# A change to a kernel

A Trainium2 kernel in raw Bass. Each change is traced through the code before it is run; then its result is given, and at the end why.

## The inputs

From the reference program:

~~~python
D_MODEL = 1024
BATCH = 1
SEQ = 512
DEPTH = 1
DEC_BATCH = 1
DEC_SEQ = 32
PAST_LEN = 512
CHUNK = 64
N_HEADS = 16
Q_LORA = 256
KV_LORA = 128
NOPE_DIM = 64
ROPE_DIM = 32
V_DIM = 64
QK_DIM = NOPE_DIM + ROPE_DIM
ROPE_THETA = 10000.0
Q_BLOCK = 128
LRU_WIDTH = D_MODEL
LRU_BLOCKS = 8
LRU_BLOCK_W = LRU_WIDTH // LRU_BLOCKS
LRU_CONV_W = 4
RG_C = 8.0
D_FF = 2816
FFN_CONV_W = 3
EPS = 1e-6
N_IN = Q_LORA + KV_LORA + ROPE_DIM + LRU_WIDTH + 2 * D_MODEL
IN_SPLITS = (Q_LORA,
             Q_LORA + KV_LORA,
             Q_LORA + KV_LORA + ROPE_DIM,
             Q_LORA + KV_LORA + ROPE_DIM + LRU_WIDTH,
             Q_LORA + KV_LORA + ROPE_DIM + LRU_WIDTH + D_MODEL)
kernel_name = 'hybrid_mla_rglru_convffn_stream_step'
~~~

The reference program's inputs, by name, type and shape:

~~~text
x_prompt: float32 [1, 512, 1024]
x_sample: float32 [1, 32, 1024]
cache_kv_latent: float32 [1, 1, 512, 128]
cache_k_rope: float32 [1, 1, 512, 32]
state_lru_h: float32 [1, 1, 1024]
state_lru_conv: float32 [1, 1, 3, 1024]
state_ffn_conv: float32 [1, 1, 2, 5632]
g_mix_norm: float32 [1, 1024]
w_in: float32 [1, 1024, 3488]
g_q_a: float32 [1, 256]
w_q_b: float32 [1, 256, 1536]
g_kv_a: float32 [1, 128]
w_kv_b: float32 [1, 128, 2048]
g_qn: float32 [1, 64]
g_qr: float32 [1, 32]
g_kn: float32 [1, 64]
g_kr: float32 [1, 32]
lru_conv_w: float32 [1, 4, 1024]
lru_conv_b: float32 [1, 1024]
w_rg: float32 [1, 8, 128, 128]
b_rg: float32 [1, 1024]
w_ig: float32 [1, 8, 128, 128]
b_ig: float32 [1, 1024]
lru_lambda: float32 [1, 1024]
w_out: float32 [1, 1024, 1024]
g_ffn_norm: float32 [1, 1024]
w_up: float32 [1, 1024, 5632]
ffn_conv_w: float32 [1, 3, 5632]
ffn_conv_b: float32 [1, 5632]
w_down: float32 [1, 2816, 1024]
~~~

## The kernel

This version passes the check below. Parts that the changes do not touch are left out, as marked.

~~~python
import numpy as np
import concourse.bass as bass
from concourse import mybir
from concourse.alu_op_type import AluOpType as ALU
F32 = mybir.dt.float32
F32R = mybir.dt.float32r
I32 = mybir.dt.int32
ACT = mybir.ActivationFunctionType
X = mybir.AxisListType.X
P = 128
D = 1024
KD = D // P
SEQ, DEC, PAST = 512, 32, 512
CHUNK = 64
NH, NOPE, ROPE, VD = 16, 64, 32, 64
# ... lines 16 to 20 left out
KF = FF // P
LAT = QL + KVL + ROPE
EPS = 1e-6
# ... lines 24 to 34 stand in the diff
NT = SEQ // P
TOK = [(i * P, 0, P) for i in range(NT)] + [(S0, LASTP, DEC)]
NTT = len(TOK)
V_GMIX, V_CW, V_CB, V_BR, V_BI, V_LAM, V_H0, V_CS, V_GFF, V_GQA = 0, 8, 40, 48, 56, 64, 72, 80, 104, 112
V_N = V_GQA + NQ
F_W, F_B, F_S = V_N, V_N + 3 * 44, V_N + 4 * 44
NU = 2 * KF
V_ALL = V_N + 6 * NU
FIRST = [("A", 0), ("B", 0)] + [("U", n) for n in range(KD)] + [("A", 1), ("B", 1)]
NF = len(FIRST)
COLUMNS = {"U": LAT, "A": LAT + D, "B": LAT + 2 * D}
I_LAT, I_IN = 0, 4
I_G = I_IN + NF
# ... lines 48 to 62 left out
class Count:
    def __init__(self, sem):
        self.sem, self.n, self.term = sem, 0, 0
    def on(self, instruction, by=1):
        instruction.then_inc(self.sem, by)
        self.n += by
        return self.value()
# ... lines 70 to 85 left out
def layer(nc, i, c, o):
    from contextlib import ExitStack
    ctx = ExitStack()
    with ctx:
        base = 16512
        def at(name, shape, offset, dtype=F32):
            return nc.alloc_sbuf_tensor_at(name, shape, dtype, offset=base + offset)
        XB = KD * T * 4
        place = 0
        def fixed(name, shape, dtype=F32):
            nonlocal place
            n = int(np.prod(shape[1:])) * 4
            t = at(name, shape, place, dtype)
            place += -(-n // 32) * 32
            return t
# ... lines 101 to 106 left out
        vec = fixed("vec", [P, V_ALL])
# ... lines 108 to 110 left out
        xT = fixed("xT", [P, KD, T])
        rsT = fixed("rsT", [P, T])
        raw = fixed("w_raw", [P, 4, KD * P])
# ... lines 114 to 120 stand in the diff
        kt_at = place
# ... lines 122 to 127 stand in the diff
        sums = fixed("sums", [P, T])
        zone = place
        Kn, Qn, kq_at = [], [], []
        for s in range(2):
            kq_at.append(place)
# ... lines 133 to 139 left out
        rot = at("rot", [P, 2, NTT, 2, ROPE], lru_at)
        v_at = place
        V = fixed("V", [P, 2, NKT, 3, VD])
        p_at = place
        Pn = fixed("Pn", [P, 3, SEQ])
# ... lines 145 to 162 stand in the diff
        vrows = at("vrows", [P, 4, P], region + D * 4)
        dgx = at("dgx", [P, NTT, P], region + D * 4 + 4 * P * 4)
        nat = at("nat", [P, NTT, LAT], qt_at)
        past = at("past", [P, PAST // P, KVL + ROPE], kt_at + 3 * NK * 4)
        krot = at("krot", [P, 4, NTT, HR], kt_at + 2 * NK * 4)
        lsq = at("lsq", [P, NTT, KVL + ROPE], zone + NTT * QL * 4)
        mxh = at("mxh", [P, KD, T], xs, F32R)
        mxl = at("mxl", [P, KD, T], xs + XB, F32R)
        out_hi = [at("out_hi2", [P, KD * P], lru_at, F32R), at("out_hi3", [P, KD * P], v_at, F32R)]
        out_lo = [at("out_lo2", [P, KD * P], kq_at[1], F32R), at("out_lo3", [P, KD * P], wq_at, F32R)]
        assert lru_at + KD * P * 4 <= v_at and v_at + KD * P * 4 <= v1_at and kq_at[1] + KD * P * 4 <= wq_at
        assert wq_at + KD * P * 4 <= lru_at
        place = region
        x2h = fixed("x2h", [P, KD, T], F32R)
        x2l = fixed("x2l", [P, KD, T], F32R)
# ... lines 178 to 185 stand in the diff
        sq2 = at("sq2", [P, 2, T], zone)
        nrm = at("nrm", [P, 2, T], zone + 2 * T * 4)
        x2ss = at("x2ss", [P, T], zone + 6 * T * 4)
        assert zone + 7 * T * 4 <= region + 2 * XB + 2 * KF * T * 4
        place = max(att_end, ffn_end)
# ... lines 191 to 193 left out
        yT = at("yT", [P, 2, T], region + 2 * 5 * P * 4)
        assert base + place <= 229368, base + place
        PS = ctx.enter_context(nc.psum_tensor("PS", [P, 8, 512], F32))
        def th(n):
            return ths[n % 6][:, :]
        def uc(n):
            return ucs[n % 6][:, :]
        def gate(kind, m):
            return gates[:, m % 3, "AB".index(kind), :]
        def values_bank(h):
# ... lines 204 to 211 stand in the diff
            return ap.rearrange("p (a b) -> p a b", a=2)
        def score_bank(p, n):
            return PS[:, 2 + 2 * ((p + n) % 2), :]
# ... lines 215 to 220 left out
        s_lw = [sem(f"lruw{s}_in") for s in range(4)]
# ... lines 222 to 226 left out
        s_free = sem("product_evacuated")
# ... lines 228 to 237 left out
        s_tap, s_uc, s_spe, s_sp = sem("conv_first_tap"), sem("conv_ready"), sem("exp_minus_lambda"), sem("softplus_ready")
# ... lines 239 to 241 left out
        s_tail, s_cut, s_h0 = sem("conv_tail_kept"), sem("sample_decay_cleared"), sem("sample_state_set")
# ... lines 243 to 255 left out
        s_hb, s_mix, s_mh, s_ml = sem("gated_recurrence"), sem("mixed"), sem("mixed_hi"), sem("mixed_lo")
        s_x2q, s_ss2, s_x2t = sem("x2_squares"), sem("x2_squares_added"), sem("x2_sums")
        s_x2z = sem("x2_sums_cleared")
        s_gc, s_sg, s_h2, s_hh, s_hl = sem("gate_conv"), sem("gate_silu"), sem("hidden"), sem("hidden_hi"), sem("hidden_lo")
# ... lines 260 to 274 left out
        def one(t, n, *rest):
            return t[(slice(None), bass.ds(n, 1)) + rest] if not isinstance(n, int) else t[(slice(None), slice(n, n + 1)) + rest]
        @block.sync
        def _(sp):
# ... lines 279 to 301 left out
            def w_in_item(t):
                kind, n = FIRST[t - I_IN] if t < I_G else gate_of(t)
# ... lines 304 to 367 left out
            with sp.Fori(0, 2) as it:
                for r in range(12):
                    m, k0 = r // 3, KD * (r % 3)
# ... lines 371 to 384 left out
        def _(pool):
            step = Count(s_pool)
# ... lines 387 to 402 left out
            def store_latents():
# ... lines 404 to 410 left out
                nc.gpsimd.tensor_tensor(k2, krot[:, 2, :, :], krot[:, 3, :, :], ALU.add).then_inc(s_krr, 1)
# ... lines 412 to 416 left out
            def scale_rotation():
# ... lines 418 to 423 left out
                pool.wait_ge(s_pool, step.value())
            def sample_fold():
                pool.wait_ge(s_nn, NTT)
                nc.gpsimd.tensor_tensor(fold, ident[:, 0:R2], ident[:, R2:], ALU.add).then_inc(s_fold, 1)
            def rotate(q):
# ... lines 429 to 431 left out
                for n in range(2):
                    by = rope[:, :, n, :].unsqueeze(2).to_broadcast([P, NTT, 2, ROPE])
                    step.on(nc.gpsimd.tensor_tensor(rot[:, n, :, :, :], qr, by, ALU.mult))
                pool.wait_ge(s_pool, step.value())
# ... lines 436 to 442 stand in the diff
                pool.wait_ge(s_pool, step.value())
                pool.wait_ge(s_hb, p + 1)
                nc.gpsimd.tensor_tensor(h_p, h_p, o_p, ALU.add).then_inc(s_mix, 1)
# ... lines 446 to 458 stand in the diff
                lru_weights(n + 4)
            conv_tail(4)
# ... lines 461 to 479 left out
            pool.wait_ge(s_ml, KD)
            nc.gpsimd.memset(x2ss[:, :], 0.0).then_inc(s_x2z, 1)
            pool.wait_ge(s_x2z, 1)
            for m in range(KD):
# ... lines 484 to 486 left out
                nc.gpsimd.tensor_tensor(x2ss[:, :], x2ss[:, :], sq2[:, m % 2, :], ALU.add).then_inc(s_ss2, 1)
            with pool.Fori(0, NU // 4) as it:
# ... lines 489 to 499 stand in the diff
            pool.dma_start(o[9][0].rearrange("a (m p) -> (a m) p", p=P), stT[8:16, :]).then_inc(s_out, 16)
            pool.dma_start(o[5][0, 0].rearrange("j (m p) -> (j m) p", p=P), stT[16:40, :]).then_inc(s_out, 16)
# ... lines 502 to 506 left out
            for m in range(KD - 2):
                pool.wait_ge(s_yn, 2 * m + 2)
                pool.dma_start(y_p[:, :, m * P:(m + 1) * P], ynat[:, m % 2, 0:NT, :]).then_inc(s_yout[m % 2], 16)
                pool.dma_start(o[1][0][:, m * P:(m + 1) * P], ynat[0:DEC, m % 2, NT, :]).then_inc(s_yout[m % 2], 16)
# ... lines 511 to 514 left out
        def _(act):
            step = Count(s_act)
            def link(ins):
                act.wait_ge(s_act, step.on(ins))
            def split_hi(t, slot, loaded, n=KD * P):
                act.wait_ge(s_w[slot % 4], loaded)
                if not isinstance(t, int) or t >= 2:
                    act.wait_ge(s_used, t - 1)
                nc.scalar.activation(hi[:, slot % 2, 0:n], raw[:, slot % 4, 0:n], ACT.Copy).then_inc(s_hi, 1)
# ... lines 524 to 556 left out
            nc.scalar.activation(vec[:, 8:V_ALL], PS[:, 2, 8:V_ALL], ACT.Copy).then_inc(s_vec, 1)
            act.wait_ge(s_vec, 2)
            nc.scalar.activation(la_s[:, :], vec[:, V_LAM:V_LAM + KD], ACT.Exp, scale=-1.0).then_inc(s_spe, 1)
# ... lines 560 to 562 left out
            for t in range(NTT):
# ... lines 564 to 568 left out
                nc.scalar.activation(junk2[:, t, :], PS[:, 3 + t, 0:QL], ACT.Square, scale=small[:, 3, t:t + 1],
                                     accum_out=small[:, 0, t:t + 1]).then_inc(s_nat, 1)
            split_hi(I_IN + 1, I_IN + 1, 32)
            def first_tap(g, n):
                u_n = U[:, n, :]
# ... lines 574 to 591 stand in the diff
                    act.wait_ge(s_sp, 1)
                if n >= 6:
                    act.wait_ge(s_bt, n - 5)
                nc.scalar.activation(th(n), u_n, ACT.Tanh, scale=la_s[:, n:n + 1]).then_inc(s_lrut, 1)
            def lru_square(n, value):
# ... lines 597 to 601 left out
                nc.scalar.activation(a2[:, n % 3, :], U[:, n, LEAD:], ACT.Square).then_inc(s_a2, 1)
# ... lines 603 to 610 left out
            def latent_columns(t):
# ... lines 612 to 614 left out
                for a in range(NQ):
                    nc.scalar.activation(cqT[:, a, c0:c0 + n], bank[:, a * P:a * P + n], ACT.Copy, scale=vec[:, V_GQA + a:V_GQA + a + 1])
                nc.scalar.activation(latT[:, c0:c0 + n], bank[:, 2 * P:2 * P + n], ACT.Copy)
                nc.scalar.activation(KT[NOPE:QK, 0, c0:c0 + n], bank[NOPE:QK, 3 * P:3 * P + n], ACT.Copy).then_inc(s_lta, 1)
# ... lines 619 to 625 stand in the diff
                    act.wait_ge(s_m2, n + 1)
                    nc.scalar.activation(th(n), th(n), ACT.Sqrt, scale=-1.0).then_inc(s_mult, 1)
            def gate_tanh(g_n):
                nc.scalar.activation(g_n, g_n, ACT.Tanh, scale=0.5).then_inc(s_gt, 1)
# ... lines 630 to 633 left out
            def evacuate_kq(q, u, bank):
# ... lines 635 to 638 left out
                if u < 3:
                    dst = Kn[q % 2][:, 4 * u:4 * u + tiles, :, :].rearrange("p t h n -> p (t h n)")
                    nc.scalar.activation(dst, PS[:, bank, 0:tiles * P], ACT.Copy).then_inc(s_kqf, 1)
                else:
                    t0 = 2 * (u - 3)
                    dst = Qn[q % 2][:, t0:t0 + tiles, :, :].rearrange("p t h n -> p (t h n)")
                    nc.scalar.activation(dst, PS[:, bank, 0:tiles * 2 * QK], ACT.Copy).then_inc(s_kqf, 1)
# ... lines 646 to 659 left out
            def evacuate_v(q, u, bank):
# ... lines 661 to 664 left out
                dst = V[p0:, q % 2, 4 * u:4 * u + tiles, 0:3:2, :]
# ... lines 666 to 677 left out
            def exps(p, n):
# ... lines 679 to 682 left out
                if n < 8:
                    w = width(n)
                    nc.scalar.activation(Pn[:, n % 3, 0:w], bank[:, 0:w], ACT.Exp, bias=sm[:, 2:3]).then_inc(s_e, 1)
                else:
                    nc.scalar.activation(Pn[:, 2, 0:HP], bank[:, 0:HP], ACT.Exp, bias=sm[:, 2:3])
                    nc.scalar.activation(Pn[0:R2, 2, HP:HP + DEC], bank[0:R2, HP:HP + DEC], ACT.Exp, bias=sm[0:R2, 2:3]).then_inc(s_e, 1)
            def probs_columns(p, n):
# ... lines 690 to 696 left out
                nc.scalar.activation(PT[:, b, 0:w], PS[:, 6 + b, 0:w], ACT.Copy).then_inc(s_ptf, 1)
            def head_sums(p, h):
# ... lines 699 to 701 left out
                nc.scalar.activation(sums[rows(h), 0:SEQ], values_bank(h)[rows(1 - h), :], ACT.Copy).then_inc(s_sum, 1)
            def sample_parts(p):
                b = p % 2
                act.wait_ge(s_pv, 9 * p + 9)
                nc.scalar.activation(PT[:, b, SP0:SP0 + P], PS[:, 6 + b, SP0:SP0 + P], ACT.Copy).then_inc(s_es, 1)
            def mixed_hi(m):
# ... lines 708 to 714 stand in the diff
                if q == 1 and v == 0:
                    act.wait_ge(s_bt, 6)
                if v < 2:
                    last = nc.scalar.activation(KT[0:NOPE, 2 * par + 1, v * 512:(v + 1) * 512], bank[NOPE:, :], ACT.Copy,
                                                scale=gkn[NOPE:, :])
# ... lines 720 to 724 left out
            def attend(p):
                kq, following = p + 2 < NP_, p + 1 < NP_
                for n in range(9):
# ... lines 728 to 735 left out
                    if n == 0 and p == 0:
                        squares_queries(1)
                        act.wait_ge(s_free, 11)
# ... lines 739 to 839 left out
            def up_block(it, b):
                for r in range(4):
# ... lines 842 to 845 left out
                    if r % 2 == 1:
                        j = r // 2
                        act.wait_ge(s_gc, it * 4 + (4 * b + r))
                        nc.scalar.activation(uct[:, j, :], uct[:, j, :], ACT.Silu,
                                             bias=vec[:, bass.ds(it * 2 + (F_B + 2 * b + j), 1)]).then_inc(s_sg, 1)
# ... lines 851 to 871 left out
            for part in range(2):
                act.wait_ge(s_yt, last + 1 + part)
                nc.scalar.activation(ynat[:, s, 2 * part:2 * part + 2, :], PS[:, (6, 0)[part], 0:2 * P].rearrange("p (a b) -> p a b", a=2), ACT.Copy).then_inc(s_yn, 1)
            act.wait_ge(s_ysample, 1)
            act.dma_start(o[1][0][:, last * P:(last + 1) * P], ynat[0:DEC, s, NT, :]).then_inc(s_ylast, 16)
        @block.vector
        def _(dve):
            step = Count(s_dve)
            tt, ts, stt = nc.vector.tensor_tensor, nc.vector.tensor_scalar, nc.vector.scalar_tensor_tensor
            def link(ins):
                dve.wait_ge(s_dve, step.on(ins))
            def split_lo(t, slot, n=KD * P):
                dve.wait_ge(s_hi, t + 1)
                tt(lo[:, slot % 2, 0:n], raw[:, slot % 4, 0:n], hi[:, slot % 2, 0:n].bitcast(F32), ALU.subtract).then_inc(s_lo, 1)
            def output_split_lo(r):
                dve.wait_ge(s_hi, I_OUT + r + 1)
                tt(out_lo[r - 2][:, :], raw[:, (I_OUT + r) % 4, :], out_hi[r - 2][:, :].bitcast(F32), ALU.subtract).then_inc(s_lo, 1)
            def newton(y, v, t):
                link(stt(t, y, -0.5, y, ALU.mult, ALU.mult))
                link(tt(t, t, v, ALU.mult))
                link(stt(y, t, 1.5, y, ALU.add, ALU.mult))
            def rsqrt(y, v, t):
# ... lines 894 to 905 stand in the diff
                nc.vector.tensor_copy(xT[:, 4:8, c0:c0 + n], PS[:, 2 * (t % 2) + 1, :].rearrange("p (k n) -> p k n", k=4)[:, :, 0:n]).then_inc(s_xTv, 1)
            def x_lo(high, low, k, g0, count):
                dve.wait_ge(s_xh, count + k + 1)
                stt(low[:, k, :], xT[:, k, :], vec[:, g0 + k:g0 + k + 1], high[:, k, :].bitcast(F32), ALU.mult, ALU.subtract).then_inc(s_xl, 1)
# ... lines 910 to 923 left out
            nc.vector.tensor_copy(rsT[:, S0:], PS[:, 1, 0:DEC]).then_inc(s_rs, 1)
# ... lines 925 to 934 left out
            link(ts(acc, q2, 1.0 / 19, 1.0 / 17, ALU.mult, ALU.add))
            for d in (15, 13, 11, 9, 7, 5, 3, 1):
                link(tt(acc, acc, q2, ALU.mult))
                link(ts(acc, acc, 1.0 / d, None, ALU.add))
            link(tt(acc, acc, q, ALU.mult))
# ... lines 940 to 945 stand in the diff
                dve.wait_ge(s_const, 16 * 8)
                ts(bc[:, KVL + NOPE:KVL + QK], bc[:, KVL + NOPE:KVL + QK], SCALE, None, ALU.mult).then_inc(s_gqr, 1)
                link(stt(gkn[:, :], gkn[:, :], SCALE, gqn[:, :], ALU.mult, ALU.mult))
# ... lines 949 to 952 left out
            def latent_tile(t):
                rs = [small[:, 1, a * NTT + t:a * NTT + t + 1] for a in range(3)]
                ts(nat[:, t, 0:QL], nat[:, t, 0:QL], rs[0], None, ALU.mult)
                stt(nat[:, t, QL:QL + KVL], nat[:, t, QL:QL + KVL], rs[1], bc[:, 0:KVL], ALU.mult, ALU.mult)
                stt(nat[:, t, QL + KVL:], nat[:, t, QL + KVL:], rs[2], bc[:, KVL + QK:], ALU.mult, ALU.mult).then_inc(s_nn, 1)
            def conv(n):
                u_n, c_n = U[:, n, :], uc(n)
# ... lines 960 to 967 stand in the diff
            def recurrence(n):
                a_n = U[:, n, LEAD:]
                dve.wait_ge(s_h0, n + 1)
                nc.vector.tensor_tensor_scan(a_n, a_n, uc(n), 0.0, ALU.mult, ALU.add).then_inc(s_rec, 1)
            def lru_input(n):
                dve.wait_ge(s_mult, n + 1)
                dve.wait_ge(s_iu, n + 1)
                tt(uc(n), th(n), uc(n), ALU.mult).then_inc(s_bt, 1)
            def gated_input(n):
                dve.wait_ge(s_lrui, n + 1)
                tt(uc(n), tmps[n % 2][:, :], uc(n), ALU.mult).then_inc(s_iu, 1)
            def past_columns():
                dve.wait_ge(s_lt, 1)
                nc.vector.tensor_copy(latT[:, SEQ:SEQ + PAST], PS[:, 4, :]).then_inc(s_lte, 1)
                dve.wait_ge(s_lt, 2)
                nc.vector.tensor_copy(KT[NOPE:QK, 0, SEQ:SEQ + PAST], PS[NOPE:QK, 5, :]).then_inc(s_lte, 1)
            def latent_columns(t):
# ... lines 985 to 989 left out
                k0 = c0 if t < NT else SEQ + PAST
# ... lines 991 to 1017 left out
            def columns(q, v, bank):
                par, bank = q % 2, PS[:, bank, :]
                dve.wait_ge(s_tr, q * 5 + (v + 1))
                if v < 3:
                    k0, c0, n = (v * 512, 0, 512) if v < 2 else (SEQ + PAST, LASTP, DEC)
# ... lines 1023 to 1044 left out
            def gate_half(item, j):
                kind, m = gate_of(item)
# ... lines 1047 to 1052 left out
                cols = slice(j * HT, (j + 1) * HT)
                tt(gate(kind, m)[:, cols], PS[:, j, 0:HT], rsT[:, cols], ALU.mult).then_inc(s_gf, 1)
            def gated_values(p, h):
                g_p = gate("A", p)[rows(h), 0:SEQ]
                dve.wait_ge(s_gt, gate_count("A", p))
                dve.wait_ge(s_pv, 9 * p + 4 * (h + 1))
                stt(g_p, g_p, 1.0, values_bank(h)[rows(h), :], ALU.add, ALU.mult).then_inc(s_o, 1)
            def gated_sample(p):
                dve.wait_ge(s_sv, p + 1)
                for h in range(2):
                    bank = PS[:, 6 + p % 2, SEQ - R2 + h * DEC:SEQ - R2 + (h + 1) * DEC]
                    g_p = gate("A", p)[rows(h), S0:]
                    stt(g_p, g_p, 1.0, bank[rows(h), :], ALU.add, ALU.mult)
# ... lines 1066 to 1075 stand in the diff
                dve.wait_ge(s_o, 3 * p + 3)
                ins = nc.vector.reciprocal(sums[:, cols], sums[:, cols])
                if j:
# ... lines 1079 to 1085 stand in the diff
                for n in range(9):
                    if n == 6 and following:
                        columns(p + 1, 4, 0)
# ... lines 1089 to 1144 left out
                        mixed_lo(n - 6)
                    if p == 7 and n < 3:
                        mixed_lo(3 + n)
# ... lines 1148 to 1158 stand in the diff
            link(nc.vector.tensor_reduce(small[:, 0, 2 * NTT:3 * NTT], lsq[:, :, KVL:], X, ALU.add))
            split_item(I_IN + 1)
            latent_norms()
            for g in range(9):
                kind, n = FIRST[g]
# ... lines 1164 to 1225 left out
                attend(p)
            gated_sample(7)
            sums_inverse(7, 0)
# ... lines 1229 to 1235 stand in the diff
            tt(h_p, h_p, o_p, ALU.add).then_inc(s_mix, 1)
            mixed_lo(7)
            output_split_lo(3)
            for m in range(KD):
                x_m = xT[:, m, :]
                dve.wait_ge(s_used, I_OUT + m + 1)
                tt(halves(x_m), up_pair(m % 4), halves(x_m), ALU.add).then_inc(s_free, 1)
                dve.wait_ge(s_xh, KD + m + 1)
                stt(x2l[:, m, :], x_m, vec[:, V_GFF + m:V_GFF + m + 1], x2h[:, m, :].bitcast(F32), ALU.mult, ALU.subtract).then_inc(s_xl, 1)
                t = I_OUT + m + (4 if m < 2 else 2)
# ... lines 1246 to 1251 stand in the diff
            dve.wait_ge(s_rsg, 1)
            newton(rsT[:, :], nrm[:, 0, :], nrm[:, 1, :])
            def up_block(it, b):
                carried = vec[:, F_S:F_S + 2 * NU].rearrange("p (s m) -> p m s", s=2)
                out_ = st2[:, :, :].rearrange("p (a b) m -> p m a b", a=2)
                for r in range(4):
                    j, is_value = divmod(r, 2)
                    u_r = upx[:, r, :]
# ... lines 1260 to 1282 stand in the diff
            for m in range(KD):
                for q in range(3):
                    t = I_DOWN + 3 * m + q + 2
# ... lines 1286 to 1289 left out
                if m == KD - 1:
                    for j in range(2):
                        dve.wait_ge(s_used, I_DOWN + 3 * (m + 1) + j)
                        cols = slice(j * HT, (j + 1) * HT)
# ... lines 1294 to 1300 stand in the diff
            nc.vector.tensor_copy(ynat[0:DEC, s, NT, :], PS[0:DEC, 1, 0:P]).then_inc(s_ysample, 1)
        @block.tensor
        def _(pe):
            mm = nc.tensor.matmul
            def product(x_h, x_l, rank, items, ready=None, midway=None, at_k=KD - 1):
                total = items[-1][2] + items[-1][3]
                for t, slot, k0, nk in items:
                    pe.wait_ge(s_lo, t + 1)
                    for k in range(nk):
                        if midway is not None and k == at_k:
                            midway()
                        if ready is not None:
                            pe.wait_ge(ready[0], ready[1] + k0 + k + 1)
# ... lines 1314 to 1320 stand in the diff
                _, p0, n = TOK[t]
                pe.wait_ge(s_xt[t], 16)
                if t >= 2:
# ... lines 1324 to 1341 left out
            for t4 in range(4):
                pe.wait_ge(s_lo, t4 + 1)
                for kk, t in [(kk, t) for kk in range(2) for t in range(NTT)] if t4 < 3 else [(kk, t) for t in range(NTT) for kk in range(2)]:
# ... lines 1345 to 1347 left out
                    cols = slice(kk * LAT, (kk + 1) * LAT)
# ... lines 1349 to 1356 left out
                if t4 == 2:
                    pe.wait_ge(s_rsn, 1)
                    for t, (c0, p0, n) in enumerate(TOK):
                        dst = PS[:, 0, c0:c0 + n] if t < NT else PS[:, 1, 0:n]
                        last = mm(dst, ones[:, :], dgx[:, t, p0:p0 + n], start=True, stop=True)
                    last.then_inc(s_rsb, 1)
            def products(it, g0, i0, x_h, x_l):
                for r in range(4):
                    pe.wait_ge(s_free, it * 4 + (g0 + r - 1))
                    product(x_h, x_l, r % 2, [(it * 4 + (i0 + r), r, 0, KD)])
            def lru(n):
                pe.wait_ge(s_lw[n % 4], 32 * (n // 4) + 32)
                pe.wait_ge(s_uc, n + 1)
                if n:
# ... lines 1371 to 1377 stand in the diff
                pe.wait_ge(s_nat, 3)
                for t in range(PAST // P):
                    last = nc.tensor.transpose(PS[:, 4, t * P:(t + 1) * P], past[:, t, 0:P], ident[:, :])
# ... lines 1381 to 1391 left out
            def keys_queries(q, u, bank):
# ... lines 1393 to 1395 left out
                for a in range(TILES[u]):
                    if u < 3:
                        t = 4 * u + a
                        k0 = t * P if t < NKT - 1 else NK - P
# ... lines 1400 to 1425 left out
            def values_in(q, u, bank):
                if u == 0:
                    pe.wait_ge(s_wv[q % 2], 32 * (q // 2) + 32)
                for a in range(TILES[u]):
                    t = 4 * u + a
                    k0 = t * P if t < NKT - 1 else NK - P
                    last = mm(PS[:, bank, a * P:(a + 1) * P], latT[:, k0:k0 + P], wkv[:, q % 2, 1, :], start=True, stop=True)
                last.then_inc(s_v, 1)
            def gate_half(item, j):
                pe.wait_ge(s_lo, item + 1)
                for k in range(KD):
                    cols = slice(k * P, (k + 1) * P)
# ... lines 1438 to 1506 left out
            def output_product(r, k0, nk):
                w_hi, w_lo = (out_hi[r - 2], out_lo[r - 2]) if r in (2, 3) else (hi[:, r % 2, :], lo[:, r % 2, :])
                for k in range(k0, k0 + nk):
                    pe.wait_ge(s_ml, k + 1)
                    cols = slice(k * P, (k + 1) * P)
# ... lines 1512 to 1681 left out
            def y_transpose(m):
# ... lines 1683 to 1688 left out
                for t, (c0, _, n) in enumerate(TOK):
                    dst = PS[0:n, 4 + 2 * s, t * P:(t + 1) * P] if t < NT else PS[0:n, 5 + 2 * s, 0:P]
                    last = nc.tensor.transpose(dst, yT[:, s, c0:c0 + n], ident[:, :])
                last.then_inc(s_yt, 1)
            def last_product(m):
                x_parts = ((hi, hh), (hi, hl), (lo, hh))
                for j, q in ((None, 0), (None, 1), (0, 2), (1, 2)):
                    k0, slot = KD * q, (3 * m + q) % 2
                    pe.wait_ge(s_lo, I_DOWN + 3 * m + q + 1)
                    for k in range(k0, min(k0 + KD, KF)):
                        cols = slice((k - k0) * P, (k - k0 + 1) * P)
# ... lines 1700 to 1706 left out
            def last_y(m):
                s = m % 2
                pe.wait_ge(s_yn, 2 * m - 2)
                for part in range(2):
                    pe.wait_ge(s_free, G_DOWN + m + 1 + part)
                    for t, (c0, _, n) in list(enumerate(TOK))[2 * part:2 + 3 * part]:
                        dst = PS[0:n, (6, 0)[part], t % 2 * P:(t % 2 + 1) * P] if t < NT else PS[0:n, 1, 0:P]
# ... lines 1714 to 1751 left out
def kernel(**inputs):
# ... lines 1753 to 1758 left out
    for name in _INS:
        a = _np.ascontiguousarray(inputs[name])
        arrays[f"in_{name}_dram"] = a
        ins[name] = nc.dram_tensor(f"in_{name}_dram", a.shape, _mybir.dt.from_np(a.dtype), kind="ExternalInput").ap()
# ... lines 1763 to 1770 left out
~~~

## The check

Each version is built for the chip and then run in the instruction-level simulator with its race detector on. The run must end, and the outputs must be finite and agree with the reference within bounds. A version can fail by a data race, a semaphore race, a deadlock, NaN or inf, wrong values, a read of memory that it has not written, or a refusal by the build. The simulator fills memory that was never written with NaN and refuses most reads of bytes that still belong to an earlier tile.

## Change 1, to the kernel above

~~~diff
--- before.py
+++ after.py
@@ -24,11 +24,14 @@
 THETA = 10000.0
 MASKED = -1e30
 SCALE = QK ** -0.5
-PAD = 4
-S0 = SEQ + PAD
+S0 = SEQ
 T = S0 + DEC
 HT = T // 2
+PAD = 4
 LEAD = 4
+US = SEQ + PAD
+TU = US + DEC
+HU = TU // 2
 NK = SEQ + PAST + DEC
 NKT = NK // P + 1
 LASTP = P - DEC
@@ -114,7 +117,7 @@
         hi = fixed("w_hi", [P, 2, KD * P], F32R)
         lo = fixed("w_lo", [P, 2, KD * P], F32R)
         region = place
-        U = fixed("U", [P, KD, LEAD + T])
+        U = fixed("U", [P, KD, LEAD + TU])
         gates = fixed("gates", [P, 3, 2, T])
         cqT = fixed("cqT", [P, NQ, T])
         latT = fixed("latT", [P, NK])
@@ -122,6 +125,7 @@
         KT = fixed("KT", [P, 4, NK])
         qt_at = place
         QT = fixed("QT", [P, 4, T])
+        place = max(place, qt_at + 4 * TU * 4)
         xs = place
         xnh = fixed("xnh", [P, KD, T], F32R)
         xnl = fixed("xnl", [P, KD, T], F32R)
@@ -145,18 +149,18 @@
         PT = fixed("PT", [P, 2, SEQ])
         rope_in = at("rope_in", [P, NTT, 2, HR], place - NTT * 2 * HR * 4)
         att_end = place
-        TB = -(-T * 4 // 32) * 32
+        TB = -(-TU * 4 // 32) * 32
         v1_at = v_at + NKT * 3 * VD * 4
         uc_at = [v1_at, v1_at + TB, lru_at, p_at, p_at + TB, p_at + 2 * TB]
         th_at = [v1_at + 2 * TB, None, lru_at + TB] + [kt_at + 2 * NK * 4 + n * TB for n in range(3)]
         assert lru_at + 2 * TB <= v_at and 3 * TB <= 2 * NK * 4
         assert v1_at + 3 * TB <= p_at and p_at + 4 * TB <= att_end - NTT * 2 * HR * 4 and v_at + 4 * 2 * P * 4 + TB <= v1_at
-        ucs = [at(f"uc{s}", [P, T], uc_at[s]) for s in range(6)]
-        a2 = at("a2", [P, 4, T], qt_at)
-        ths = [a2[:, 3, :] if th_at[s] is None else at(f"th{s}", [P, T], th_at[s]) for s in range(6)]
+        ucs = [at(f"uc{s}", [P, TU], uc_at[s]) for s in range(6)]
+        a2 = at("a2", [P, 4, TU], qt_at)
+        ths = [a2[:, 3, :] if th_at[s] is None else at(f"th{s}", [P, TU], th_at[s]) for s in range(6)]
         lruw = at("lruw", [P, 4, 2, P], v_at)
-        tmps = [at("tmp0", [P, T], v_at + 4 * 2 * P * 4), at("tmp1", [P, T], p_at + 3 * TB)]
-        assert region + D * 4 + 4 * P * 4 + NTT * P * 4 <= region + KD * (LEAD + T) * 4
+        tmps = [at("tmp0", [P, TU], v_at + 4 * 2 * P * 4), at("tmp1", [P, TU], p_at + 3 * TB)]
+        assert region + D * 4 + 4 * P * 4 + NTT * P * 4 <= region + KD * (LEAD + TU) * 4
         xnat = at("xnat", [P, NTT, D], zone)
         junk = at("junk", [P, D], region)
         junk2 = at("junk2", [P, NTT, QL], zone)
@@ -178,8 +182,8 @@
         assert region + 2 * XB <= kt_at - NK * 4
         hh = fixed("hh", [P, KF, T], F32R)
         hl = fixed("hl", [P, KF, T], F32R)
-        upx = fixed("upx", [P, 4, LEAD + T])
-        uct = fixed("uct", [P, 4, T])
+        upx = fixed("upx", [P, 4, LEAD + TU])
+        uct = fixed("uct", [P, 4, TU])
         stT = fixed("stT", [P, P])
         st2T = fixed("st2T", [P, 2, P])
         ffn_end = place
@@ -204,8 +208,12 @@
             return PS[:, 3 + 2 * h, :]
         def rows(h):
             return slice(h * VD, (h + 1) * VD)
+        def joined(bank):
+            return PS[:, bank:bank + 2, :].rearrange("p a b -> p (a b)")[:, 512 - HT:512 + HT]
+        def joined_half(bank, j):
+            return PS[:, bank + j, 0:HT] if j else PS[:, bank, 512 - HT:512]
         def pair(g):
-            return PS[:, 2 * (g % 2):2 * (g % 2) + 2, 0:HT]
+            return joined(2 * (g % 2))
         def up_pair(r):
             return PS[:, 2 * r:2 * r + 2, 0:HT]
         def halves(ap):
@@ -436,7 +444,7 @@
                 nc.gpsimd.tensor_tensor(q1, rot[:, 0, :, :, 0:HR], rot[:, 1, :, :, HR:], ALU.subtract)
                 nc.gpsimd.tensor_tensor(q2, rot[:, 1, :, :, 0:HR], rot[:, 0, :, :, HR:], ALU.add).then_inc(s_qr, 1)
             def mix(p):
-                o_p, h_p = gate("A", p), U[:, p, LEAD:]
+                o_p, h_p = gate("A", p), U[:, p, LEAD:LEAD + T]
                 pool.wait_ge(s_o, 3 * p + 3)
                 pool.wait_ge(s_ri, p + 1)
                 step.on(nc.gpsimd.tensor_tensor(o_p, o_p, sums[:, :], ALU.mult))
@@ -446,13 +454,13 @@
             pool.wait_ge(s_lout, 64)
             def conv_tail(n):
                 pool.wait_ge(s_free, n + 3)
-                tail = U[:, n, LEAD + T - 72:].rearrange("p (a b) -> p a b", b=36)[:, :, 33:36]
+                tail = U[:, n, LEAD + TU - 72:].rearrange("p (a b) -> p a b", b=36)[:, :, 33:36]
                 nc.gpsimd.tensor_copy(st[:, 2:8, n].rearrange("p (a b) -> p a b", a=2), tail).then_inc(s_tail, 1)
             def sample_starts(n):
                 pool.wait_ge(s_a2, n + 1)
-                step.on(nc.gpsimd.memset(U[:, n, LEAD + S0 - 1:LEAD + S0], 0.0))
+                step.on(nc.gpsimd.memset(U[:, n, LEAD + US - 1:LEAD + US], 0.0))
                 pool.wait_ge(s_bt, n + 1)
-                nc.gpsimd.tensor_copy(uc(n)[:, S0 - 1:S0], vec[:, V_H0 + n:V_H0 + n + 1]).then_inc(s_h0, 1)
+                nc.gpsimd.tensor_copy(uc(n)[:, US - 1:US], vec[:, V_H0 + n:V_H0 + n + 1]).then_inc(s_h0, 1)
             for n in range(4):
                 conv_tail(n)
                 pool.wait_ge(s_lrui, n + 1)
@@ -489,11 +497,13 @@
                 for j in range(2):
                     pool.wait_ge(s_sg, it * 2 + (j + 1))
                     pool.wait_ge(s_gc, it * 4 + (2 * j + 2))
-                    nc.gpsimd.tensor_tensor(uct[:, 2 + j, :], uct[:, j, :], uct[:, 2 + j, :], ALU.mult).then_inc(s_h2, 1)
+                    h_j = uct[:, 2 + j, 0:T]
+                    nc.gpsimd.tensor_tensor(h_j[:, 0:SEQ], uct[:, j, 0:SEQ], h_j[:, 0:SEQ], ALU.mult)
+                    nc.gpsimd.tensor_tensor(h_j[:, S0:], uct[:, j, US:], uct[:, 2 + j, US:], ALU.mult).then_inc(s_h2, 1)
                     pool.wait_ge(s_h2, it * 2 + (j + 1))
-                    nc.gpsimd.tensor_copy(one(hh, it * 2 + j, slice(None))[:, 0], uct[:, 2 + j, :]).then_inc(s_hh, 1)
+                    nc.gpsimd.tensor_copy(one(hh, it * 2 + j, slice(None))[:, 0], h_j).then_inc(s_hh, 1)
                     pool.wait_ge(s_hh, it * 2 + (j + 1))
-                    nc.gpsimd.tensor_tensor(one(hl, it * 2 + j, slice(None))[:, 0], uct[:, 2 + j, :],
+                    nc.gpsimd.tensor_tensor(one(hl, it * 2 + j, slice(None))[:, 0], h_j,
                                             one(hh, it * 2 + j, slice(None))[:, 0].bitcast(F32), ALU.subtract).then_inc(s_hl, 1)
             pool.wait_ge(s_stc, 1)
             pool.dma_start(o[4][0].rearrange("a (m p) -> (a m) p", p=P), stT[0:8, :]).then_inc(s_out, 16)
@@ -574,18 +584,18 @@
                 act.wait_ge(s_free, g + 1)
                 if n >= 6:
                     act.wait_ge(s_rec, n - 5)
-                link(nc.scalar.activation(u_n[:, LEAD + S0 - 3:LEAD + S0], vec[:, V_CS:V_CS + 24].rearrange("p (j m) -> p m j", j=3)[:, n, :],
+                link(nc.scalar.activation(u_n[:, LEAD + US - 3:LEAD + US], vec[:, V_CS:V_CS + 24].rearrange("p (j m) -> p m j", j=3)[:, n, :],
                                           ACT.Copy))
-                nc.scalar.activation(uc(n), u_n[:, 1:1 + T], ACT.Identity, scale=vec[:, V_CW + n:V_CW + n + 1],
+                nc.scalar.activation(uc(n), u_n[:, 1:1 + TU], ACT.Identity, scale=vec[:, V_CW + n:V_CW + n + 1],
                                      bias=vec[:, V_CB + n:V_CB + n + 1]).then_inc(s_tap, 1)
             def lru_gates(n):
                 u_n = U[:, n, LEAD:]
                 act.wait_ge(s_lru, n + 1)
                 act.wait_ge(s_tail, n + 1)
-                step.on(nc.scalar.activation(halves(u_n), PS[:, 4:6, 0:HT], ACT.Sigmoid, bias=vec[:, V_BR + n:V_BR + n + 1]))
+                step.on(nc.scalar.activation(halves(u_n), PS[:, 4:6, 0:HU], ACT.Sigmoid, bias=vec[:, V_BR + n:V_BR + n + 1]))
                 if n >= 2:
                     act.wait_ge(s_iu, n - 1)
-                nc.scalar.activation(halves(tmps[n % 2][:, :]), PS[:, 6:8, 0:HT], ACT.Sigmoid,
+                nc.scalar.activation(halves(tmps[n % 2][:, :]), PS[:, 6:8, 0:HU], ACT.Sigmoid,
                                      bias=vec[:, V_BI + n:V_BI + n + 1]).then_inc(s_lrui, 1)
                 act.wait_ge(s_act, step.value())
                 if n == 0:
@@ -619,7 +629,7 @@
             def last_states():
                 act.wait_ge(s_rec, KD)
                 blocks = slice(0, KD)
-                ends = U[:, blocks, LEAD + T - 72:].rearrange("p n (a b) -> p n a b", b=36)[:, :, :, 35]
+                ends = U[:, blocks, LEAD + TU - 72:].rearrange("p n (a b) -> p n a b", b=36)[:, :, :, 35]
                 nc.scalar.activation(st[:, 0:2, blocks].rearrange("p a n -> p n a"), ends, ACT.Copy).then_inc(s_ends, 1)
             def lru_mults(first, end):
                 for n in range(first, end):
@@ -708,7 +718,7 @@
                 act.wait_ge(s_mix, m + 1)
                 if m == 0:
                     act.wait_ge(s_used, I_OUT)
-                nc.scalar.activation(mxh[:, m, :], U[:, m, LEAD:], ACT.Copy, scale=0.5).then_inc(s_mh, 1)
+                nc.scalar.activation(mxh[:, m, :], U[:, m, LEAD:LEAD + T], ACT.Copy, scale=0.5).then_inc(s_mh, 1)
             def columns_left(q, v, bank):
                 par, bank = q % 2, PS[:, bank, :]
                 act.wait_ge(s_tr, q * 5 + (v + 1))
@@ -894,12 +904,8 @@
                 link(ts(y.bitcast(I32), v.bitcast(I32), -0.5, float(0x5F3759DF), ALU.mult, ALU.add))
                 for _ in range(3):
                     newton(y, v, t)
-            nc.vector.memset(xT[:, :, SEQ:S0], 0.0)
-            nc.vector.memset(cqT[:, :, SEQ:S0], 0.0)
             nc.vector.memset(ones[:, :], 1.0)
             nc.vector.memset(zero[:, :], 0.0)
-            nc.vector.memset(rsT[:, SEQ:S0], 1.0)
-            nc.vector.memset(sums[:, SEQ:S0], 1.0)
             nc.vector.memset(small[0:LASTP, 2, NT:NTT], 1.0).then_inc(s_cpre, 1)
             for t, (c0, _, n) in enumerate(TOK):
                 dve.wait_ge(s_xTd, t + 1)
@@ -940,6 +946,7 @@
             link(ts(mxl_, lam, -1.0, 0.0, ALU.mult, ALU.max))
             link(stt(acc, acc, 2.0, mxl_, ALU.mult, ALU.add))
             ts(la_s[:, :], acc, -8.0, None, ALU.mult).then_inc(s_sp, 1)
+            nc.vector.memset(U[:, :, LEAD + SEQ:LEAD + US], 0.0)
             nc.vector.memset(U[:, :, 0:LEAD], 0.0).then_inc(s_dve, 1)
             step.n += 1
             def latent_norms():
@@ -960,8 +967,8 @@
                 w = [vec[:, V_CW + 8 * j + n:V_CW + 8 * j + n + 1] for j in range(4)]
                 dve.wait_ge(s_tap, n + 1)
                 for j in (1, 2):
-                    link(stt(c_n, u_n[:, 1 + j:1 + j + T], w[j], c_n, ALU.mult, ALU.add))
-                stt(c_n, u_n[:, 4:4 + T], w[3], c_n, ALU.mult, ALU.add).then_inc(s_uc, 1)
+                    link(stt(c_n, u_n[:, 1 + j:1 + j + TU], w[j], c_n, ALU.mult, ALU.add))
+                stt(c_n, u_n[:, 4:4 + TU], w[3], c_n, ALU.mult, ALU.add).then_inc(s_uc, 1)
             def lru_m2(n):
                 dve.wait_ge(s_a2, n + 1)
                 stt(th(n), a2[:, n % 3, :], 1.0, th(n), ALU.add, ALU.mult).then_inc(s_m2, 1)
@@ -1066,10 +1073,11 @@
                     last = nc.vector.tensor_copy(sums[rows(h), S0:], bank[rows(1 - h), :])
                 last.then_inc(s_o, 1)
             def gated_recurrence(p):
-                h_p = U[:, p, LEAD:]
+                h_p, g_p = U[:, p, LEAD:], gate("B", p)
                 dve.wait_ge(s_ends, 1)
                 dve.wait_ge(s_gt, gate_count("B", p))
-                stt(h_p, gate("B", p), 1.0, h_p, ALU.add, ALU.mult).then_inc(s_hb, 1)
+                stt(h_p[:, 0:SEQ], g_p[:, 0:SEQ], 1.0, h_p[:, 0:SEQ], ALU.add, ALU.mult)
+                stt(h_p[:, S0:T], g_p[:, S0:], 1.0, h_p[:, US:], ALU.add, ALU.mult).then_inc(s_hb, 1)
             def sums_inverse(p, j):
                 cols = slice(j * HT, (j + 1) * HT)
                 dve.wait_ge(s_sum, 2 * p + 2)
@@ -1079,7 +1087,7 @@
                     ins.then_inc(s_ri, 1)
             def mixed_lo(m):
                 dve.wait_ge(s_mh, m + 1)
-                stt(mxl[:, m, :], U[:, m, LEAD:], 0.5, mxh[:, m, :].bitcast(F32), ALU.mult, ALU.subtract).then_inc(s_ml, 1)
+                stt(mxl[:, m, :], U[:, m, LEAD:LEAD + T], 0.5, mxh[:, m, :].bitcast(F32), ALU.mult, ALU.subtract).then_inc(s_ml, 1)
             def attend(p):
                 kq, following = p + 2 < NP_, p + 1 < NP_
                 gate_items = fills(p)
@@ -1148,11 +1156,16 @@
                     if p == 7 and n == 8:
                         mixed_lo(6)
                 gated_values(p, 1)
+            def evacuate_padded(dst, bank):
+                tt(dst[:, 0:SEQ], joined(bank)[:, 0:SEQ], rsT[:, 0:SEQ], ALU.mult)
+                tt(dst[:, US:TU], joined(bank)[:, S0:], rsT[:, S0:], ALU.mult).then_inc(s_free, 1)
             def evacuate_first(g):
                 kind, n = FIRST[g]
                 dve.wait_ge(s_used, I_IN + g + 1)
-                dst = U[:, n, LEAD:] if kind == "U" else gate(kind, n)
-                tt(halves(dst), pair(g), halves(rsT[:, :]), ALU.mult).then_inc(s_free, 1)
+                if kind == "U":
+                    evacuate_padded(U[:, n, LEAD:], 2 * (g % 2))
+                else:
+                    tt(gate(kind, n), pair(g), rsT[:, :], ALU.mult).then_inc(s_free, 1)
             dve.wait_ge(s_nat, NTT)
             link(tt(lsq[:, :, :], nat[:, :, QL:], nat[:, :, QL:], ALU.mult))
             nc.vector.tensor_reduce(small[:, 0, NTT:2 * NTT], lsq[:, :, 0:KVL], X, ALU.add)
@@ -1229,7 +1242,7 @@
             output_split_lo(2)
             sums_inverse(7, 1)
             dve.wait_ge(s_ri, NP_)
-            o_p, h_p = gate("A", 7), U[:, 7, LEAD:]
+            o_p, h_p = gate("A", 7), U[:, 7, LEAD:LEAD + T]
             dve.wait_ge(s_o, 3 * NP_)
             link(tt(o_p, o_p, sums[:, :], ALU.mult))
             dve.wait_ge(s_hb, NP_)
@@ -1246,6 +1259,7 @@
                 if m < 2 or m >= 4:
                     split_lo(t, t)
             nc.vector.memset(upx[:, :, 0:LEAD], 0.0)
+            nc.vector.memset(upx[:, :, LEAD + SEQ:LEAD + US], 0.0)
             dve.wait_ge(s_x2t, 1)
             ts(halves(nrm[:, 0, :]), PS[:, 4:6, 0:HT], 1.0 / D, EPS, ALU.mult, ALU.add).then_inc(s_ms, 1)
             split_lo(I_UP + 2, 2)
@@ -1260,23 +1274,23 @@
                     dst = uct[:, 2 * is_value + j, :]
                     m0 = j + KF * is_value
                     dve.wait_ge(s_used, it * 4 + (I_UP + 4 * b + r + 1))
-                    tt(halves(u_r[:, LEAD:]), up_pair(r), halves(rsT[:, :]), ALU.mult).then_inc(s_free, 1)
+                    evacuate_padded(u_r[:, LEAD:], 2 * r)
                     if b or r > 1:
                         split_lo(it * 4 + (I_UP + 4 * b + r + 2), r + 2)
                     elif r == 0:
                         split_lo(I_UP + 3, 3)
                     dve.wait_ge(s_free, it * 4 + (G_UP + 4 * b + r + 1))
-                    link(nc.vector.tensor_copy(u_r[:, LEAD + S0 - 2:LEAD + S0], carried[:, bass.ds(it * 2 + (2 * b + m0), 1), :][:, 0]))
+                    link(nc.vector.tensor_copy(u_r[:, LEAD + US - 2:LEAD + US], carried[:, bass.ds(it * 2 + (2 * b + m0), 1), :][:, 0]))
                     w = [vec[:, bass.ds(it * 2 + (F_W + NU * a + 2 * b + m0), 1)] for a in range(3)]
                     bias = vec[:, bass.ds(it * 2 + (F_B + 2 * b + m0), 1)]
                     if b and r == 0:
                         dve.wait_ge(s_hl, it * 2 + 2)
-                    link(ts(dst, u_r[:, 2:2 + T], w[0], bias if is_value else None, ALU.mult, ALU.add) if is_value
-                         else ts(dst, u_r[:, 2:2 + T], w[0], None, ALU.mult))
-                    link(stt(dst, u_r[:, 3:3 + T], w[1], dst, ALU.mult, ALU.add))
-                    tail = u_r[:, LEAD + T - 72:].rearrange("p (a b) -> p a b", b=36)[:, :, 34:36]
+                    link(ts(dst, u_r[:, 2:2 + TU], w[0], bias if is_value else None, ALU.mult, ALU.add) if is_value
+                         else ts(dst, u_r[:, 2:2 + TU], w[0], None, ALU.mult))
+                    link(stt(dst, u_r[:, 3:3 + TU], w[1], dst, ALU.mult, ALU.add))
+                    tail = u_r[:, LEAD + TU - 72:].rearrange("p (a b) -> p a b", b=36)[:, :, 34:36]
                     step.on(nc.vector.tensor_copy(out_[:, bass.ds(it * 2 + (2 * b + m0), 1)][:, 0], tail))
-                    stt(dst, u_r[:, 4:4 + T], w[2], dst, ALU.mult, ALU.add).then_inc(s_gc, 1)
+                    stt(dst, u_r[:, 4:4 + TU], w[2], dst, ALU.mult, ALU.add).then_inc(s_gc, 1)
             up_block(0, 0)
             with Loop(dve, NU // 4 - 1, [(step, 16)]) as it:
                 up_block(it, 1)
@@ -1294,7 +1308,7 @@
                         tt(yT[:, m % 2, cols], PS[:, 2 * (m % 2) + j, 0:HT], xT[:, m, cols], ALU.add).then_inc(s_free, 1)
                     break
                 dve.wait_ge(s_used, I_DOWN + 3 * (m + 1))
-                tt(halves(yT[:, m % 2, :]), pair(m), halves(xT[:, m, :]), ALU.add).then_inc(s_free, 1)
+                tt(yT[:, m % 2, :], pair(m), xT[:, m, :], ALU.add).then_inc(s_free, 1)
             last, s = KD - 1, (KD - 1) % 2
             dve.wait_ge(s_yt, last + 2)
             dve.wait_ge(s_yout[s], 32 * (last // 2))
@@ -1314,7 +1328,7 @@
                         cols = slice(k * P, (k + 1) * P)
                         for w, x, first in ((hi, x_h, True), (hi, x_l, False), (lo, x_h, False)):
                             for j in range(2):
-                                last = mm(PS[:, 2 * rank + j, 0:HT], w[:, slot % 2, cols], x[:, k0 + k, j * HT:(j + 1) * HT],
+                                last = mm(joined_half(2 * rank, j), w[:, slot % 2, cols], x[:, k0 + k, j * HT:(j + 1) * HT],
                                           start=(k0 + k == 0 and first), stop=(k0 + k == total - 1 and w is lo))
                     last.then_inc(s_used, 1)
             def x_transpose(t):
@@ -1371,7 +1385,7 @@
                     pe.wait_ge(s_lrui, n)
                 for a in range(2):
                     for j in range(2):
-                        last = mm(PS[:, 4 + 2 * a + j, 0:HT], lruw[:, n % 4, a, :], uc(n)[:, j * HT:(j + 1) * HT], start=True, stop=True)
+                        last = mm(PS[:, 4 + 2 * a + j, 0:HU], lruw[:, n % 4, a, :], uc(n)[:, j * HU:(j + 1) * HU], start=True, stop=True)
                 last.then_inc(s_lru, 1)
             def past_transposes():
                 pe.wait_ge(s_state, 32)
~~~

### Trace

1. Hunks in order.
 - Constants: S0 = 512, T = 544, HT = 272. New US = 516, TU = 548, HU = 274, which are the old S0, T and HT.
 - U, uc, th, a2, tmps, upx and uct take TU. Every other token tile takes the smaller T.
 - `place = max(place, qt_at + 4 * TU * 4)`, since a2 lies over QT.
 - `joined` and `joined_half` are new, `pair` becomes flat, `up_pair` keeps 0:HT.
 - Pool: mix takes 544 columns, conv_tail and sample_starts use TU and US, the hidden product is split in two.
 - ACT: taps and sigmoids take TU and HU, and mixed_hi changes width.
 - DVE: pad memsets of xT, cqT, rsT and sums go; pad memsets of U and upx come. gated_recurrence and the evacuations are split.
 - PE: `product` writes `joined_half`, lru writes 0:HU.

2. Layout. The limit sum cannot be formed, but tiles only shrink. QT is 4·544·4 = 8704 bytes, a2 is 4·548·4 = 8768, and `max` reserves 8768. XB = 8·544·4 = 17408, a multiple of 32, so `mxl` at xs+XB is legal.
 `assert region + 2 * XB <= kt_at - NK * 4`: U 17664 + gates 13056 + cqT 4352 = 35072 on the right, 34816 on the left. It holds.
 `zone + 7*T*4`: zone is 39296 + 16896 + 8768 + 34816 + 2176 = 101952 past region, plus 15232 gives 117184; the right side is 34816 + 95744 = 130560. It holds. TB stays 2208; 6304 ≤ 6912 for tmp0.

3. PSUM addresses. `joined_half(2*rank, 0)` is bank 2·rank, columns 240:512; j=1 is the next bank, 0:272. `joined` flattens two banks and takes 240:784, 544 contiguous values. Tokens 0..271 land at 240..511 and 272..543 at 512..783: they match `x[..., j*HT:(j+1)*HT]`. Each matmul stays in one bank, and each bank gets its own `start` at k=0, so the zero-region rule in the Trainium skill (PSUM page) is kept.

4. Does every reader of a `product` result use the new columns? `evacuate_first` reads `joined(2*(g%2))`, matching `product` with rank g % 2. The down loop reads `pair(m)` flat. The final m = 7 reads `PS[:, 2*(m%2)+j, 0:HT]`, and it belongs to `last_product`, a separate function whose matmul lines are left out. Output projections read `up_pair(m % 4)` at 0:HT and come from `output_product`, also separate. The up blocks read `joined(2*r)` with r 0..3. The up product's call is left out; the printed `products` covers only two ranks. If it goes through `product` with rank r the columns agree. No printed line contradicts that.

5. Pad of U: who writes columns LEAD+512..LEAD+515? `nc.vector.memset(U[:, :, LEAD + SEQ:LEAD + US], 0.0)`, on DVE before any evacuation. ACT then writes LEAD+513..515 of the sample state after `s_free` g+1, which a later DVE instruction raises. The tap reads 1..548, all written.

6. Does that memset destroy early aliases? Rows are 2208 bytes; it hits 2064, 4272, 6480 and 8688 past region: junk, vrows, dgx t=0 columns 84..87, and dgx t=4 columns 124..127, the last bytes of dgx. PE reads the latter in `dgx[:, t, p0:p0+n]` with p0 = 96. DVE earlier copied `PS[:, 1, 0:DEC]` to rsT, the result of exactly that t=4 matmul, the last of its run; matmuls complete in order. The copy's own wait is left out, but its operand needs that result. vrows feeds `vec`, already consumed through lambda. Junk's sums precede the norm that fills dgx.

7. Tails. LEAD+TU−72 = 480; a=0, b 33..35 gives 513..515, tokens 509..511; a=1 gives 549..551, the last three sample tokens. `sample_starts` clears 519 and seeds uc[515], just before sample column 516. Scan, tanh, square and halves all have 548; lru matmuls write 274 per bank and are read at HU.

8. gated_recurrence: for p=0 the first instruction covers 0:512 in place. The second writes 512:544 from 516:548. Is the overlap harmful? Output trails input by 4 ascending, so a value is read before it is overwritten. The Trainium skill (VectorE) warns of this for the 2-port mode, which needs a single source; this has two tensors. The last state is safe: `dve.wait_ge(s_ends, 1)`. Pool and ACT then read LEAD:LEAD+T after s_hb. Only the second instruction increments; the Trainium skill calls VectorE a strict FIFO, and `latent_tile` in the same style increments on its third write.

9. Hidden product on Pool: first 0:512, then 512:544 from 516:548, the same downward shift within each partition. Both inputs are SBUF fp32. Cores differ only by partition, so no cross-core read arises. The copy waits s_h2, and `dve.wait_ge(s_hl, it * 2 + 2)` guards reuse of uct. Silu over all 548 columns sees finite pads, since conv reads zeros and state.

10. upx pads: memset 516..519 before the first `up_block`; the carried copy writes 518..519 after `s_free`, so each trip has 516..517 zero. Evacuation never touches the pads. The memset follows the wait on `s_used` for the last output product, so older tiles in that span used by output products are finished.

11. Removed memsets: xT, cqT, rsT and sums now have no gap. sums 0:512 comes from `head_sums`, 512:544 from `gated_sample`. Half 0 covers 0:272 and needs only s_sum; the s_o wait is still in the printed code. `s_cpre` rides on the surviving memset of `small`, so no wait count moves. s_free still gains one per evacuation.

12. x2l[:, 0] now covers the last 256 bytes of U row 7, not 128. Its write comes after `dve.wait_ge(s_used, I_OUT + m + 1)`, an increment that PE makes only after waiting for s_ml 8 from `mixed_lo(7)`, and `mixed_lo(7)` waits for s_mh 8, so both readers are through.

13. Weighing: no printed fault was found. The riskiest new accesses are `joined(2 * r)` in the up blocks, whose producer is partly unseen, and the shifted in-place writes, closed by ascending two-source order. The U memset is closed by the copy of the t=4 result. The forecast is a pass.

Verdict before the run: it passes the check (chance of passing: 85 in 100).

### Result

The version passed the check. It also gave the right result on a Trainium2 chip.

## Why change 1 passed

A near version read memory that it had not written, or went out of bounds:

~~~text
RuntimeError: Attempt to read data for sbuf tensor U_64 (id: 21) accessed memory that's potentially conflicting with
  - junk_101 (line 95, 
~~~

From that version to this one:

~~~diff
--- before.py
+++ after.py
@@ -126,4 +126,5 @@
         qt_at = place
         QT = fixed("QT", [P, 4, T])
+        place = max(place, qt_at + 4 * TU * 4)
         xs = place
         xnh = fixed("xnh", [P, KD, T], F32R)
@@ -180,5 +181,4 @@
         x2l = fixed("x2l", [P, KD, T], F32R)
         assert region + 2 * XB <= kt_at - NK * 4
-        assert qt_at + 4 * TU * 4 <= zone
         hh = fixed("hh", [P, KF, T], F32R)
         hl = fixed("hl", [P, KF, T], F32R)
@@ -947,4 +947,5 @@
             link(stt(acc, acc, 2.0, mxl_, ALU.mult, ALU.add))
             ts(la_s[:, :], acc, -8.0, None, ALU.mult).then_inc(s_sp, 1)
+            nc.vector.memset(U[:, :, LEAD + SEQ:LEAD + US], 0.0)
             nc.vector.memset(U[:, :, 0:LEAD], 0.0).then_inc(s_dve, 1)
             step.n += 1
@@ -1259,4 +1260,5 @@
                     split_lo(t, t)
             nc.vector.memset(upx[:, :, 0:LEAD], 0.0)
+            nc.vector.memset(upx[:, :, LEAD + SEQ:LEAD + US], 0.0)
             dve.wait_ge(s_x2t, 1)
             ts(halves(nrm[:, 0, :]), PS[:, 4:6, 0:HT], 1.0 / D, EPS, ALU.mult, ALU.add).then_inc(s_ms, 1)
~~~

A token tile lost its gap while U, uc and th kept it, so something new must write U's gap. Before the change, the evacuation `tt(halves(dst), pair(g), halves(rsT[:, :]), ALU.mult)` filled all 548 columns after LEAD. `evacuate_padded` now writes only `dst[:, 0:SEQ]` and `dst[:, US:TU]`. ACT's copy fills LEAD+513 to LEAD+515, which leaves LEAD+512 (buffer column 516).

The first tap reads `u_n[:, 1:1 + TU]`, columns 1 to 548, and so includes it. In row 0 that word lies at 516·4 = 2064 bytes past `region`, inside the 4096 bytes of `junk`. The line that keeps it right is `nc.vector.memset(U[:, :, LEAD + SEQ:LEAD + US], 0.0)`, on DVE before the evacuations.

The near version lacks this line, and its message names a read of U over bytes of `junk`. The likely reader is the tap of block 0; the message does not print the instruction. The rule, that the simulator refuses most reads of bytes that still belong to an earlier tile, comes from the stated check and the message.

The added `nc.vector.memset(upx[:, :, LEAD + SEQ:LEAD + US], 0.0)` does the same for upx columns 516 and 517, which the carried copy into 518 and 519 leaves out. A version without that line alone was not run.

The trace in hindsight. Step 5 decided it: it names the memset as writer of the gap, ACT's 513..515 and the tap's reach of 1..548. Step 6 correctly places the row 0 gap at 2064, inside junk, and step 10 closes the upx gap.

Step 4 rested on left-out lines for the up product, the output product and `last_product`; step 6 rested on them for the wait before the rsT copy and for when junk and vrows are done with. The result settles that these fit in the version run. Step 13 ranks `joined(2 * r)` and the shifted writes first, although the near version broke at the U gap, which it names only afterwards.

To carry over. When padding is dropped from a producer's tile but kept in the consumer's buffer, list every pad column that a shifted convolution read reaches and find its new writer, especially where the buffer lies over an earlier tile.
